# A change to a kernel

A Trainium2 kernel in raw Bass. Each change is traced through the code before it is run; then its result is given, and at the end why.

## The inputs

From the reference program:

~~~python
D_MODEL = 1024
BATCH = 1
SEQ = 512
DEPTH = 1
SSM_WIDTH = 512
SSM_GROUP = 16
SSM_GROUPS = SSM_WIDTH // SSM_GROUP
SSM_STATE = 64
DT_MIN = 0.001
DT_MAX = 0.1
N_HEADS = 8
N_KV_HEADS = 2
HEAD_DIM = 64
Q_PER_KV = N_HEADS // N_KV_HEADS
ATTN_WIDTH = N_HEADS * HEAD_DIM
KV_WIDTH = N_KV_HEADS * HEAD_DIM
WINDOW = 128
BLOCK = 128
SPLITS = (SSM_WIDTH,
          SSM_WIDTH + ATTN_WIDTH,
          SSM_WIDTH + ATTN_WIDTH + KV_WIDTH,
          SSM_WIDTH + ATTN_WIDTH + 2 * KV_WIDTH,
          SSM_WIDTH + ATTN_WIDTH + 2 * KV_WIDTH + D_MODEL)
IN_COLS = SSM_WIDTH + ATTN_WIDTH + 2 * KV_WIDTH + 2 * D_MODEL
N_GROUPS = 4
EXPERTS_PER_GROUP = 4
N_EXPERTS = N_GROUPS * EXPERTS_PER_GROUP
TOP_K = 2
D_EXPERT = 256
EPS = 1e-6
NEG = -1e30
kernel_name = "hybrid_s5_swa_sink_hmoe"
~~~

The reference program's inputs, by name, type and shape:

~~~text
x: float32 [1, 512, 1024]
norm_mix: float32 [1, 1024]
w_in: float32 [1, 1024, 3328]
ssm_lam_re: float32 [1, 32, 64]
ssm_lam_im: float32 [1, 32, 64]
ssm_log_dt: float32 [1, 32]
ssm_b_re: float32 [1, 32, 64, 16]
ssm_b_im: float32 [1, 32, 64, 16]
ssm_c_re: float32 [1, 32, 16, 64]
ssm_c_im: float32 [1, 32, 16, 64]
ssm_d: float32 [1, 512]
w_ssm_glu_val: float32 [1, 512, 1024]
w_ssm_glu_gate: float32 [1, 512, 1024]
q_norm: float32 [1, 64]
k_norm: float32 [1, 64]
attn_sinks: float32 [1, 8]
w_attn_up: float32 [1, 512, 1024]
w_out: float32 [1, 1024, 1024]
norm_ffn: float32 [1, 1024]
w_coarse: float32 [1, 1024, 4]
w_fine: float32 [1, 1024, 16]
w_expert_up: float32 [1, 16, 1024, 512]
w_expert_down: float32 [1, 16, 256, 1024]
~~~

## The kernel

This version passes the check below. Parts that the changes do not touch are left out, as marked.

~~~python
import math
from contextlib import ExitStack
import concourse.bass as bass
from concourse import mybir
F32 = mybir.dt.float32
F32R = mybir.dt.float32r
I32 = mybir.dt.int32
U32 = mybir.dt.uint32
ALU = mybir.AluOpType
ACT = mybir.ActivationFunctionType
AX_X = mybir.AxisListType.X
P = 128
# ... lines 13 to 19 left out
def hybrid_layer(nc, x, norm_mix, w_in, lam_re, lam_im, log_dt, b_re, b_im, c_re, c_im, d_skip,
                 w_glu_val, w_glu_gate, q_norm, k_norm, sinks, w_attn_up, w_out, norm_ffn,
                 w_coarse, w_fine, w_up, w_down, out):
    SEQ, D = x.shape[1], x.shape[2]
    DC = D // P
    TT = SEQ // P
    SSM_W = d_skip.shape[1]
    CT_ = SSM_W // P
# ... lines 28 to 33 left out
    TCH = 2 * GCH
    HEADS, HD = sinks.shape[1], q_norm.shape[1]
    KVH = 2
    QPK = HEADS // KVH
    AW = HEADS * HD
    KW = KVH * HD
    NG = w_coarse.shape[2]
    NE = w_fine.shape[2]
    EPG = NE // NG
    DE = w_down.shape[2]
# ... lines 44 to 50 stand in the diff
    y_rows = nc.dram_tensor("y_rows", [NE * CAP, D], F32, kind="Internal").ap()
    y_all = nc.dram_tensor("y_all", [NE * SEQ, D], F32, kind="Internal").ap()
    with ExitStack() as ctx:
# ... lines 54 to 57 left out
        SLOT = DC * 512
        DOWN = 2 * D
        SSM_FLOATS = 2 * 512 + 2 * 512 + 2 * SPC * (SUB + 1) * TCH + 512 + 2 * 512 + 2 * 512 + 2 * 512 + 6 * 512
        PIECE = DC * 256
        sizes = dict(raw=2 * PIECE, pair=4 * PIECE, ht=2 * SLOT, uz=CT_ * 512, qy=4 * 512, gs=SLOT, ga=SLOT, u4=ST * CH,
                     att=3 * 1024, v=TT * KW, kt=KVH * SEQ, ssm=max(SSM_FLOATS, 4 * DOWN + 6 * 256))
        arena_at = (nc.sbuf_base + 31) // 32 * 32
# ... lines 65 to 67 left out
        at, off = {}, 0
# ... lines 69 to 77 left out
            return v
        def rounded(name, where, start, shape):
            return nc.alloc_sbuf_tensor_at(name, shape, F32R, offset=arena_at + 4 * (at[where] + start))
        raw = [part("raw", s * PIECE, PIECE) for s in range(2)]
# ... lines 82 to 87 stand in the diff
        m_low = rounded("m_low", "ga", 0, [P, DC, SEQ])
        down = [part("ssm", s * DOWN, DOWN, k=2, n=D) for s in range(2)]
        up_high = [rounded(f"up_high{s}", "gs", s * SLOT, [P, SLOT]) for s in range(2)]
        down_high = [rounded(f"down_high{s}", "ssm", (2 + s) * DOWN, [P, DOWN]) for s in range(2)]
        down_low = [rounded(f"down_low{s}", "ssm", s * DOWN, [P, DOWN]) for s in range(2)]
# ... lines 93 to 96 left out
        x2 = part("uz", 0, SLOT, t=TT, d=D)
# ... lines 98 to 100 left out
        zT = part("uz", 0, CT_ * 512, c=CT_, t=SEQ)
        qT = part("qy", 0, 4 * 512, h=4, t=SEQ)
# ... lines 103 to 141 left out
        pick = [rounded(f"pick{i}", "att", 1280 + 512 * i, [P, TT, CAP])[:] for i in range(2)]
        gath = [part("pair", D * i, D) for i in range(2 * TT)]
        ident = sb("ident", [P, P])
        before = sb("before", [P, P])
        ones = sb("ones", [P, P])
        slot_no = sb("slot_no", [P, CAP])
# ... lines 148 to 177 left out
        tg = rounded("tg", "att", 1024, [P, NE, TT, 4])
        pos = sb("pos", [P, NE, TT])
# ... lines 180 to 182 left out
        idx_all = sb("idx_all", [P, NE], U32)
        gate_all = sb("gate_all", [P, NE])
# ... lines 185 to 189 left out
        pj = [bank("pj0"), bank("pj1")]
        tp = [bank("tp0"), bank("tp1")]
        sc = [bank("sc0"), bank("sc1")]
# ... lines 193 to 202 left out
        zy_high, zy_low = sem("zy_high"), sem("zy_low")
        m_high_done, m_low_done = sem("m_high_done"), sem("m_low_done")
# ... lines 205 to 210 left out
        pj_full, tp_full = sem("pj_full"), sem("tp_full")
# ... lines 212 to 218 left out
        pT_done, av_done = sem("pT_done"), sem("av_done")
# ... lines 220 to 226 left out
        z_sq, z_arg, z_th, z_done = (sem(n) for n in ("z_sq", "z_arg", "z_th", "z_done"))
        mg_full, mg_act, mg_free, merged_done = (sem(n) for n in ("mg_full", "mg_act", "mg_free", "merged_done"))
        x2_done = sem("x2_done")
# ... lines 230 to 234 left out
        pick_done, idx_full, idx_done = (sem(n) for n in ("pick_done", "idx_full", "idx_done"))
# ... lines 236 to 269 left out
        n_pj, n_tp = len(pj_order), len(tp_order)
# ... lines 271 to 276 left out
                 [("in", G0 + 256 * i) for i in range(DC)] + [("merge", P * m) for m in range(DC)] + \
                 [("out", 256 * i) for i in range(D // 256)]
# ... lines 279 to 285 stand in the diff
        ring = [part(name, o, SLOT) for name, o in (places[split_place(P_OUT + e)] for e in range(4))]
        up_low = [rounded(f"up_low{e}", *places[split_place(P_OUT + e)], [P, SLOT]) for e in range(4)]
        def piece_size(n):
            return 3 * 512 if pieces[n][0] == "merge" else PIECE
        def piece_used(eng, n):
            if n < P_QKV:
                eng.wait_ge(pj_full, pj_order.index(("u", 2 * n + 1)) + 1)
            elif n < P_G:
                eng.wait_ge(pj_full, pj_order.index(("qkv", TT * (n - P_QKV + 1) - 1)) + 1)
            elif n < P_M:
                eng.wait_ge(pj_full, pj_order.index(("gate", 2 * (n - P_G) + 1)) + 1)
# ... lines 297 to 303 stand in the diff
            else:
                eng.wait_ge(low_done_v, on_dve.index(n) + 1)
        def piece_loads(n):
            return sum(16 * (3 if pieces[j][0] == "merge" else 1) for j in range(n % 2, n + 1, 2))
        def split_high(n):
# ... lines 309 to 314 left out
            nc.scalar.activation(w_high[split_place(n)][:, 0:z], raw[n % 2][:, 0:z], ACT.Copy).then_inc(high_done, 1)
        def split_low(eng, n):
            eng.wait_ge(high_done, n + 1)
            z = piece_size(n)
            s = split_place(n)
            eng.tensor_tensor(w_low[s][:, 0:z], raw[n % 2][:, 0:z], w_high[s][:, 0:z].bitcast(F32), ALU.subtract
                              ).then_inc(low_done_p if n in on_pool else low_done_v, 1)
        def half(h):
            return slice(h * SLOT // 2, (h + 1) * SLOT // 2)
        def piece_w(n, /, **dims):
# ... lines 325 to 330 stand in the diff
            return part("att", (m % 2) * 1536, 1536, f=3, t=SEQ)
        def bc(v, shape):
            return v.broadcast_to(shape)
# ... lines 334 to 336 left out
        def _(sp):
            for t in range(TT):
                sp.dma_start(x_in[:, t, :], x[0, t * P:(t + 1) * P, :]).then_inc(x_loaded[t], 16)
            def load_piece(n):
                kind, c0 = pieces[n]
# ... lines 342 to 344 left out
                if kind == "merge":
                    v = raw[n % 2][:, 0:1536].rearrange("p (f k n) -> p f k n", f=3, k=4)
                    for f, w in enumerate((w_glu_gate, w_glu_val, w_attn_up)):
                        sp.dma_start(v[:, f], w[0, :, c0:c0 + P].rearrange("(k p) n -> p k n", p=P)).then_inc(done, 16)
                else:
                    w = w_in if kind == "in" else w_out
                    sp.dma_start(raw[n % 2].rearrange("p (k n) -> p k n", k=DC),
                                 w[0, :, c0:c0 + 256].rearrange("(k p) n -> p k n", p=P)).then_inc(done, 16)
# ... lines 353 to 358 left out
            for f, m in enumerate((c_re, c_im)):
                sp.dma_start(c_raw[:, f], m[0].rearrange("(c g) h p -> (g h) c p", c=CT_)).then_inc(small_loaded, 16)
# ... lines 361 to 369 left out
            sp.wait_ge(uT_done, CT_)
            for j in range(SUB):
                for q in range(SPC):
                    sp.dma_start(u4[j * TCH:(j + 1) * TCH, q::SPC, :],
# ... lines 374 to 380 stand in the diff
            for e in range(2):
                sp.dma_start(down[e], w_down[0, e].rearrange("(k p) n -> p k n", p=P)).then_inc(down_loaded[e], 16)
            for e in range(4):
                piece_used(sp, P_OUT + e)
# ... lines 385 to 407 left out
            for t in range(TT):
                sp.wait_ge(sum_done, t + 1)
                sp.dma_start(out[0, t * P:(t + 1) * P, :], x2[:, t, :]).then_inc(out_stored, 16)
# ... lines 411 to 416 left out
        def _(g):
# ... lines 418 to 429 left out
            def inverse_root(dst, src, width, ready, n, done):
                g.wait_ge(ready, n)
                g.tensor_tensor(dst, src, half_col[:, 0:width], ALU.pow).then_inc(done, 1)
# ... lines 433 to 452 left out
            def rotations(c):
# ... lines 454 to 461 left out
                while m < CH // 2:
# ... lines 463 to 478 left out
                    g.tensor_tensor(Ec[:, :, m + 1:2 * m], tq[:, 0], tq[:, 1], ALU.subtract)
                    link(g.tensor_tensor(Es[:, :, m + 1:2 * m], tq[:, 2], tq[:, 3], ALU.add))
                g.sem_inc(e_done, 1)
            g.wait_ge(rot_done, 1)
# ... lines 483 to 489 stand in the diff
                rotations(c)
                split_low(g, P_G + 2 * c + 1)
# ... lines 492 to 495 left out
            def gather(e2, e, n_free):
                if n_free is not None:
                    g.wait_ge(xt_full, n_free)
                g.tensor_copy(idx[:, e2:e2 + 1], idx_all[:, bass.ds(e, 1)]).then_inc(idx_taken, 1)
# ... lines 500 to 507 left out
            def low_down(e2, e):
                g.wait_ge(down_high_done, e + 1)
                g.tensor_tensor(down_low[e2][:], down[e2].rearrange("p k n -> p (k n)"), down_high[e2][:].bitcast(F32), ALU.subtract
                                ).then_inc(down_low_done, 1)
            g.wait_ge(idx_done, 1)
            gather(0, 0, None)
            gather(1, 1, None)
            g.wait_ge(idx_done, 2)
# ... lines 516 to 521 stand in the diff
                    low_down(1 - r, i * 2 + (r + 1))
            for e in range(NE - 3, NE):
# ... lines 524 to 531 left out
            with g.If(over > 0):
# ... lines 533 to 540 left out
                g.dma_start(y_all[0:NE * CAP, :], y_rows).then_inc(o_copy, 16)
# ... lines 542 to 549 left out
        def _(act):
# ... lines 551 to 566 left out
            for n in range(2 * TT):
# ... lines 568 to 570 left out
                act.activation(h_high[:, 4 * f:4 * f + 4, t * P:(t + 1) * P], tp[b][:].rearrange("p (k n) -> p k n", k=4),
                               ACT.Copy).then_inc(h_high_done, 1)
                if n in (TT - 1, 2 * TT - 1):
                    split_high(n // TT)
            for c in range(CT_):
                n, b, _ = uses(pj_order, ("u", c))
                act.wait_ge(pj_full, n + 1)
                act.activation(uT[:, c].rearrange("p j n -> p n j"), pj[b][:].rearrange("p (n j) -> p n j", j=SUB),
                               ACT.Copy).then_inc(pj_free[b], 1)
# ... lines 580 to 583 left out
            for j in range(3 * TT):
                n, b, _ = uses(pj_order, ("qkv", j))
                W = KW if j < TT else 2 * KW
                act.wait_ge(pj_full, n + 1)
                if j >= 2:
                    act.wait_ge(qk_norm, j - 1)
                act.activation(qk_sq[j % 2][:, 0:W // HD, :], pj[b][:, 0:W], ACT.Square).then_inc(qk_evac, 1)
                if j < TT:
                    act.activation(v_tok[:, j, :], pj[b][:, KW:2 * KW], ACT.Copy).then_inc(v_done, 1)
# ... lines 593 to 598 stand in the diff
                    act.wait_ge(pj_full, n + 1)
                    dst = ts_gate[:, i, :] if i < DC else ta_gate[:, i - DC, :]
                    act.activation(dst, pj[b][:], ACT.Tanh, scale=0.5).then_inc(pj_free[b], 1)
                    if i % 2 == 0:
                        split_high(P_G + 1 + i // 2)
                    act.wait_ge(pj_free[b], used + 1)
                    act.sem_inc(gates_done, 1)
                if i % 4 == 0 and i < 2 * DC:
# ... lines 607 to 609 left out
                    for f in range(2):
                        n, b, _ = uses(tp_order, ("w", c, f))
                        act.wait_ge(tp_full, n + 1)
                        act.activation(w1T[:, f], tp[b][:], ACT.Copy).then_inc(tp_free[b], 1)
# ... lines 614 to 628 left out
                if i % 2 == 0 and i >= 2:
                    a = i // 2 - 1
                    n, b, _ = uses(pj_order, ("av", a))
                    act.wait_ge(pj_full, n + 1)
                    blk, kv = a // KVH, a % KVH
                    act.activation(qT[:, 2 * kv:2 * kv + 2, blk * P:(blk + 1) * P],
                                   pj[b][:, 0:2 * P].rearrange("p (h q) -> p h q", h=2), ACT.Copy).then_inc(pj_free[b], 1)
                    act.wait_ge(pj_free[b], uses(pj_order, ("av", a))[2] + 1)
                    act.sem_inc(av_done, 1)
                if i % 2 == 0 and i < 2 * DC:
                    a = i // 2
                    W = 2 * P if a >= KVH else P
# ... lines 641 to 646 left out
                if i % 2 == 1:
                    a = i // 2
                    if a:
                        act.wait_ge(pj_full, uses(pj_order, ("av", a - 1))[0] + 1)
                    for f in range(2 if a >= KVH else 1):
                        n, b, _ = uses(tp_order, ("pt", a, f))
                        act.wait_ge(tp_full, n + 1)
                        act.activation(pT[:, f], tp[b][:], ACT.Copy).then_inc(tp_free[b], 1)
                        act.wait_ge(tp_free[b], uses(tp_order, ("pt", a, f))[2] + 1)
                        act.sem_inc(pT_done, 1)
                if i % 4 == 3:
# ... lines 658 to 680 stand in the diff
                if m:
                    merged_high(m - 1)
            merged_high(DC - 1)
            for n in range(P_OUT + 1, NP):
                split_high(n)
            for t in range(TT):
                act.wait_ge(x2_done, NOUT * (t + 1))
                act.activation(part("att", t % 2 * D, D), x2[:, t, :], ACT.Square, accum_out=ssq[:, TT + t:TT + t + 1]).then_inc(sq_done, 1)
# ... lines 689 to 693 left out
            def high_up(e4, e, rnd, h):
# ... lines 695 to 698 left out
                act.activation(up_high[e4 % 2][:, half(h)], ring[e4][:, half(h)], ACT.Copy).then_inc(up_high_done, 1)
            def high_down(e4, e, rnd):
# ... lines 701 to 703 left out
                act.activation(down_high[e4 % 2][:], down[e4 % 2].rearrange("p k n -> p (k n)"), ACT.Copy).then_inc(down_high_done, 1)
            def high_rows(e4, e):
                for f in range(2):
                    act.wait_ge(xt_full, e * 2 + (f + 1))
                    act.activation(xt_high[e4 % 2][:, 4 * f:4 * f + 4, :], tp[f][:].rearrange("p (k n) -> p k n", k=4),
                                   ACT.Copy).then_inc(xt_high_done, 1)
            def high_act(e4, e):
                act.wait_ge(at_full, e + 1)
                act.activation(at_high[e4 % 2][:], sc[1][:, 0:2 * P].rearrange("p (k n) -> p k n", k=2), ACT.Copy).then_inc(at_high_done, 1)
            def rows_out(e4, e, n_store):
# ... lines 714 to 717 left out
                for h in range(2):
                    act.activation(y_out[b][:, h * 512:(h + 1) * 512], mb[h][:], ACT.Copy,
                                   scale=gate_all[:, bass.ds(e, 1)]).then_inc(y_scaled, 1)
                act.wait_ge(y_scaled, (e + 1) * 2)
                act.dma_start(y_rows[bass.ds(e * CAP, CAP), :], y_out[b]).then_inc(y_stored[b], 16)
            def step(r, e, rnd, before=True, two_before=True, last=False):
# ... lines 724 to 732 left out
                act.activation(th_e[r % 2], pj[r % 2][:, 0:DE], ACT.Tanh, scale=0.5).then_inc(th_done, 1)
# ... lines 734 to 757 left out
            with act.If(over > 0):
                for b in range(2):
                    act.wait_ge(y_stored[b], 8 * NE)
                with act.Fori(0, MORE) as j:
                    with act.Fori(0, NE) as e:
                        act.wait_ge(o_up, j * NE + e + 1)
                        act.activation(th_e[0], pj[0][:, 0:DE], ACT.Tanh, scale=0.5).then_inc(o_th, 1)
# ... lines 765 to 774 left out
        def _(v):
# ... lines 776 to 784 left out
            tt, ts, stt = v.tensor_tensor, v.tensor_scalar, v.scalar_tensor_tensor
# ... lines 786 to 945 left out
            def qk_turned(j):
# ... lines 947 to 949 left out
                src = tp[b][:, 0:2 * P].rearrange("p (h n) -> p h n", h=2)
# ... lines 951 to 957 left out
            def input_weights(c):
                s0 = slice(c * SPC, (c + 1) * SPC)
                if c:
                    v.wait_ge(tp_full, uses(tp_order, ("w", c - 1, 1))[0] + 1)
                br, bi = Bre[:, s0], Bim[:, s0]
                mark(v.tensor_copy(w1[:, 0, :, SUB - 1, :], br))
                mark(v.tensor_copy(w1[:, 1, :, SUB - 1, :], bi))
                for i in range(SUB - 1):
                    a, b_ = (bc(pw[:, f, SUB - 1 - i, s0].rearrange("p (s o) -> p s o", o=1), [P, SPC, TCH]) for f in range(2))
                    cmul((w1[:, 0, :, i, :], w1[:, 1, :, i, :]), (br, bi), (a, b_), lambda k: lt(k))
                settle()
                v.sem_inc(w1_done, 1)
            lt = lambda k: small_t[:, k]
            def output_weights(c):
                s0 = slice(c * SPC, (c + 1) * SPC)
                if c:
                    v.wait_ge(y_full, c)
                cr, cn = Cre[:, s0], Cim[:, s0]
                mark(v.tensor_copy(CLre[:, :, 0, :], cr))
                mark(v.tensor_copy(CLim[:, :, 0, :], cn))
                for j in range(1, SUB + 1):
                    a, b_ = (bc(pw[:, f, j, s0].rearrange("p (s o) -> p s o", o=1), [P, SPC, TCH]) for f in range(2))
                    mark(tt(lt(0), cr, a, ALU.mult))
                    mark(tt(lt(1), cn, b_, ALU.mult))
                    mark(tt(lt(2), cn, a, ALU.mult))
                    mark(tt(lt(3), cr, b_, ALU.mult))
                    settle()
                    mark(tt(CLre[:, :, j, :], lt(0), lt(1), ALU.add))
                    mark(tt(CLim[:, :, j, :], lt(2), lt(3), ALU.subtract))
                    settle()
                v.sem_inc(cl_done, 1)
            def softmax(a):
                blk, kv = a // KVH, a % KVH
                W = 2 * P if blk else P
                p_ = probs[a % 2]
                k0 = 2 * P - W
                if a >= 2:
                    v.wait_ge(tp_full, uses(tp_order, ("pt", a - 2, 1 if (a - 2) >= KVH else 0))[0] + 1)
# ... lines 996 to 1008 left out
                tt(st(2), snk, st(0), ALU.subtract).then_inc(m_ready, 1)
# ... lines 1010 to 1016 left out
            def scan_tile(c):
                v.wait_ge(bu_full, c + 1)
                v.wait_ge(e_done, c + 1)
                if c:
                    v.wait_ge(z_done, c)
                X, Y = (mb[i][:].rearrange("p (q n) -> p q n", q=SPC) for i in range(2))
# ... lines 1023 to 1043 left out
                mark(tt(Sre[:, :, 1:CH], tb[0][:, :, L], tb[2][:, :, L], ALU.subtract))
                settle()
                mark(tt(tb[0][:, :, L], wr, Es[:, :, L], ALU.mult))
                mark(tt(tb[2][:, :, L], wi, Ec[:, :, L], ALU.mult))
                settle()
# ... lines 1049 to 1063 stand in the diff
                    f1.rearrange("p (j n) -> p j n", j=SUB), ALU.add, ALU.mult).then_inc(z_done, 1)
            for j in range(3 * TT):
                qk_variance(j)
                if j >= 1:
# ... lines 1068 to 1086 stand in the diff
                    scan_tile(i // 4)
                if i % 4 == 2 and i // 4 + 1 < CT_:
# ... lines 1089 to 1101 stand in the diff
                settle()
                v.sem_inc(m_low_done, 1)
            v.wait_ge(gates_done, 2 * DC)
            for m in range(DC):
                G, V, A = merge_banks(m)
# ... lines 1107 to 1109 left out
                v.wait_ge(mg_full, 3 * (m + 1))
# ... lines 1111 to 1115 left out
                stt(t3[:, 1, :], t3[:, 1, :], 0.25, t3[:, 2, :], ALU.mult, ALU.add).then_inc(merged_done, 1)
                if m:
                    merged_low(m - 1)
            merged_low(DC - 1)
            v.wait_ge(x_again, 16)
# ... lines 1121 to 1131 stand in the diff
                        norm2_turned(t - 1)
            norm2(TT - 1)
            norm2_turned(TT - 1)
            v.wait_ge(lg_full, TT)
            link(v.tensor_copy(lg[:], sc[0][:, 0:TT * (NG + NE)].rearrange("p (t n) -> p t n", t=TT)))
# ... lines 1137 to 1147 left out
            tt(r(0, NG), coarse, bc(col(0), [P, TT, NG]), ALU.subtract).then_inc(r_dve, 1)
# ... lines 1149 to 1164 left out
            tt(s_(6), s_(2), s_(1), ALU.subtract).then_inc(r_dve, 1)
# ... lines 1166 to 1179 left out
            link(v.tensor_copy(tg[:, :, :, 1], ev(r(8))))
            mark(tt(tg[:, :, :, 2], ev(r(8)), tg[:, :, :, 1].bitcast(F32), ALU.subtract))
            settle()
            v.wait_ge(lg_full, TT + 1)
            link(v.tensor_copy(r(10), sc[0][:, 0:TT * NE].rearrange("p (t e) -> p t e", t=TT)))
# ... lines 1185 to 1202 stand in the diff
                    fs = (slice(None), slice(4 * f, 4 * f + 4), slice(None))
                    tt(xt_low[e4 % 2][fs], tp[f][:].rearrange("p (k n) -> p k n", k=4), xt_high[e4 % 2][fs].bitcast(F32),
                       ALU.subtract).then_inc(xt_done, 1)
# ... lines 1206 to 1209 left out
            def low_act(e4, e):
                v.wait_ge(at_high_done, e + 1)
                tt(at_low[e4 % 2][:], sc[1][:, 0:2 * P].rearrange("p (k n) -> p k n", k=2), at_high[e4 % 2][:].bitcast(F32),
                   ALU.subtract).then_inc(at_done, 1)
            def swiglu(e4, e):
                b = e4 % 2
                v.wait_ge(th_done, e + 1)
                stt(a1_e[b], th_e[b], 1.0, pj[b][:, 0:DE], ALU.add, ALU.mult).then_inc(act_done, 1)
                v.wait_ge(act_done, e * 2 + 1)
                stt(act_e[b], a1_e[b], 0.5, pj[b][:, DE:UP_N], ALU.mult, ALU.mult).then_inc(act_done, 1)
            def step(r, e, before=True, last=False):
# ... lines 1221 to 1225 left out
                    low_act((r + 3) % 4, e - 1)
                if not last:
# ... lines 1228 to 1233 stand in the diff
                link(tt(r(9), r(oh), r(10), ALU.mult))
                link(v.tensor_reduce(s_(12), r(9), AX_X, ALU.add))
                link(stt(s_(11), s_(11), float(CAP), s_(12), ALU.mult, ALU.add))
                for j in range(1, MORE + 1):
                    link(ts(s_(13), s_(12), float(j * CAP), float((NE - 1) * CAP), ALU.is_ge, ALU.mult))
# ... lines 1239 to 1242 left out
            v.tensor_scalar(flag[0:1, 0:1], flag_f[0:1, 0:1], float(CAP), None, ALU.is_gt).then_inc(flag_done, 1)
# ... lines 1244 to 1252 left out
            with v.If(over > 0):
                for b in range(2):
                    v.wait_ge(y_stored[b], 8 * NE)
                with v.Fori(0, MORE) as j:
                    ts(pos[:], pos[:], float(-CAP), None, ALU.add).then_inc(o_pos, 1)
                    v.wait_ge(o_pos, j + 1)
                    v.sem_inc(gather_turn, 1)
                    with v.Fori(0, NE) as e:
                        tt(pick[0], bc(slot_no[:].rearrange("p (o n) -> p o n", o=1), [P, TT, CAP]),
                           bc(pos[:, bass.ds(e, 1), :].rearrange("p e (t o) -> p (e t) o", o=1), [P, TT, CAP]),
                           ALU.is_equal).then_inc(o_pick, 1)
                        v.wait_ge(o_idxf, j * NE + e + 1)
                        v.tensor_copy(idx[:, 0:1], sc[0][:, 128:129])
                        v.tensor_reduce(gate[:, 0:1], sc[0][:, 129:131], AX_X, ALU.add).then_inc(o_idx, 1)
# ... lines 1267 to 1271 left out
                        stt(a1_e[0], th_e[0], 1.0, pj[0][:, 0:DE], ALU.add, ALU.mult).then_inc(o_act, 1)
                        v.wait_ge(o_act, (j * NE + e) * 2 + 1)
                        stt(act_e[0], a1_e[0], 0.5, pj[0][:, DE:UP_N], ALU.mult, ALU.mult).then_inc(o_act, 1)
# ... lines 1275 to 1284 left out
        def _(pe):
# ... lines 1286 to 1291 left out
            for t in range(TT):
                pe.wait_ge(xn_done, t + 1)
                for f in range(2):
                    b = fill(tp_order, tp_free, ("h", t, f))
# ... lines 1296 to 1306 stand in the diff
                low_ready(pe, n)
            both = lambda hl, *ix: tuple(x[(slice(None),) + ix] for x in hl)
            h_hl = (h_high, h_low)
            for b in range(2):
                pe.wait_ge(tp_free[b], TT)
            for c in range(CT_):
# ... lines 1313 to 1316 left out
                c0 = c % 2 * P
                product(pj[b][:], [(both(w, k, slice(c0, c0 + P)), both(h_hl, k, slice(None))) for k in range(DC)]
                        ).then_inc(pj_full, 1)
# ... lines 1320 to 1332 left out
            def turn_qk(j):
                pe.wait_ge(qk_norm, j + 1)
                b = fill(tp_order, tp_free, ("qkt", j))
                for k in range(2):
                    ins = pe.transpose(tp[b][:, k * P:(k + 1) * P],
                                       qk_nrm[j % 4][:, 2 * k:2 * k + 2, :].rearrange("p h d -> p (h d)"), ident[:])
                ins.then_inc(tp_full, 1)
            for j in range(3 * TT):
# ... lines 1341 to 1343 left out
                b = fill(pj_order, pj_free, ("qkv", j))
                tok = slice(j % TT * P, (j % TT + 1) * P)
# ... lines 1346 to 1353 stand in the diff
                t0 = blk * P
                pe.wait_ge(qT_done, 3 * TT)
# ... lines 1356 to 1372 left out
            def values(a):
# ... lines 1374 to 1385 left out
                ins.then_inc(pj_full, 1)
# ... lines 1387 to 1393 left out
            def own_inputs(c):
                pe.wait_ge(cl_done, c + 1)
                b = fill(tp_order, tp_free, ("k", c))
                for q in range(SPC):
                    s = c * SPC + q
                    dst = tp[b][0:TCH, q * P:(q + 1) * P]
# ... lines 1400 to 1412 left out
            def chunk_outputs(c):
# ... lines 1414 to 1416 left out
                for q in range(SPC):
                    dst = yb[:, :, q * TCH:(q + 1) * TCH]
                    pe.matmul(dst, u4[:, c * SPC + q, :], toep[:, q, :], start=q == 0, stop=False, skip_group_check=True)
                for q in range(SPC):
                    dst = yb[:, :, q * TCH:(q + 1) * TCH]
# ... lines 1422 to 1430 left out
            for i in range(2 * DC + 1):
                if i < 2 * DC:
                    if i % 2 == 0:
                        piece_ready(P_G + i // 2)
                    w = piece_w(P_G + i // 2, k=DC, n=256)
                    b = fill(pj_order, pj_free, ("gate", i))
# ... lines 1437 to 1442 stand in the diff
                    turn_input_weights(i // 4)
                if i % 4 == 1:
# ... lines 1445 to 1451 left out
                    turn_probs(i // 2)
# ... lines 1453 to 1471 stand in the diff
                if t:
# ... lines 1473 to 1486 left out
            for t in range(TT):
                for p_ in range(NOUT):
                    if t == 0:
# ... lines 1490 to 1499 stand in the diff
                        router(t - 1)
# ... lines 1501 to 1505 left out
            pe.matmul(sc[0][:, 0:TT * NE], before[:], flat(6), start=True, stop=False)
# ... lines 1507 to 1518 stand in the diff
                for f in range(2):
# ... lines 1520 to 1524 left out
            def up(e4, e):
# ... lines 1526 to 1529 left out
                for h in range(2):
# ... lines 1531 to 1534 left out
                    for k in range(h * DC // 2, (h + 1) * DC // 2):
                        xs, ws = both((xt_high[e4 % 2], xt_low[e4 % 2]), k), both(w, k)
# ... lines 1537 to 1548 left out
            def down_(e4, e):
# ... lines 1550 to 1554 left out
                for h in range(2):
                    ins = product(mb[h][:], [(both((at_high[e4 % 2], at_low[e4 % 2]), k), both(w, k, slice(h * 512, (h + 1) * 512)))
                                             for k in range(2)])
# ... lines 1558 to 1563 stand in the diff
                    n4 = (e4 + 1) % 4
                    turn_rows(n4, e + 1, (rnd if e4 < 3 else rnd + 1) * 32 + (16 * (n4 // 2) + 16))
# ... lines 1566 to 1572 stand in the diff
            with pe.Fori(0, NE // 4 - 2) as i:
                for r in range(4):
                    step(r, i * 4 + (r + 4), i + 1)
            for e in range(NE - 4, NE):
                step(e % 4, e, e // 4, last=e == NE - 1)
# ... lines 1578 to 1614 left out
_OUTS = [((1, 512, 1024), 'float32')]
def kernel(**inputs):
# ... lines 1617 to 1631 left out
    got = tuple(r.results[0][f"out_{i}_dram"] for i in range(len(_OUTS)))
    return got[0]
~~~

## The check

Each version is built for the chip and then run in the instruction-level simulator with its race detector on. The run must end, and the outputs must be finite and agree with the reference within bounds. A version can fail by a data race, a semaphore race, a deadlock, NaN or inf, wrong values, a read of memory that it has not written, or a refusal by the build. The simulator fills memory that was never written with NaN and refuses most reads of bytes that still belong to an earlier tile. The race detector takes semaphore waits and drains, with what follows from them, as order. Queue order serves between TensorE's matmuls and transposes, except in the row-tile case below; on another engine it does not order a compute instruction's write after an earlier compute instruction's read, whatever the distance. It also counts as data races, when nothing orders them, two engines on one PSUM bank and 32-partition quadrant, reads included; two matmuls from different row tiles of one tiling mode into one bank and quadrant; and two Pool instructions in which different Q7 cores both read or both write the same 16 partitions, the cores being counted from each operand's start partition. A wait on an engine's compute instruction covers its earlier compute instructions. Most reads of SBUF or PSUM bytes last written under another tensor's name are refused, padding included.

## Change 1, to the kernel above

~~~diff
--- before.py
+++ after.py
@@ -44,7 +44,7 @@
     UP_N = 2 * DE
     CAP = P
     MORE = SEQ // CAP - 1
-    EARLY = 2
+    LISTS = [0, 2, NE // 2, NE]
     NQ = 2 * KVH * QPK // 2
     assert CH == P and TCH * SUB == P and SPC * TCH == P and HD * 2 == P and UP_N == 512
     h2_rows = nc.dram_tensor("h2_rows", [SEQ, D], F32, kind="Internal").ap()
@@ -82,6 +82,8 @@
         places = [("pair", 0), ("pair", 2 * PIECE), ("ht", 0), ("ht", 2 * PIECE)]
         w_high = [rounded(f"w_high{s}", name, o, [P, PIECE]) for s, (name, o) in enumerate(places)]
         w_low = [rounded(f"w_low{s}", name, o + PIECE, [P, PIECE]) for s, (name, o) in enumerate(places)]
+        pair_ht = nc.alloc_sbuf_tensor_at("pair_ht", [P, 2, 2, 2, PIECE], F32R, offset=arena_at + 4 * at["pair"])
+        out_high, out_low = pair_ht[:, :, :, 0], pair_ht[:, :, :, 1]
         h_high = rounded("h_high", "ht", 0, [P, DC, SEQ])
         h_low = rounded("h_low", "ht", SLOT, [P, DC, SEQ])
         m_high = rounded("m_high", "gs", 0, [P, DC, SEQ])
@@ -279,7 +281,7 @@
         NP = len(pieces)
         P_U, P_QKV, P_G, P_M, P_OUT = 0, 2, 5, 5 + DC, 5 + 2 * DC
         NOUT = NP - P_OUT
-        on_pool = [n for n in range(NP) if n == 0 or P_G <= n < P_M]
+        on_pool = [n for n in range(NP) if n == 0 or P_G < n < P_M]
         on_dve = [n for n in range(NP) if n not in on_pool]
         def split_place(n):
             return n % 2 if n < P_OUT + 2 else 2 + n % 2
@@ -297,7 +299,7 @@
             elif n < P_OUT:
                 eng.wait_ge(mg_full, 3 * (n - P_M + 1))
             else:
-                eng.wait_ge(pj_full, n_pj + NOUT * (TT - 1) + n - P_OUT + 1)
+                eng.wait_ge(pj_full, n_pj + NOUT * (TT - 1) + (n - P_OUT) // 2 * 2 + 2)
         def low_ready(eng, n):
             if n in on_pool:
                 eng.wait_ge(low_done_p, on_pool.index(n) + 1)
@@ -325,6 +327,10 @@
             z = piece_size(n)
             pat = "p (%s) -> p %s" % (" ".join(dims), " ".join(dims))
             return [w[split_place(n)][:, 0:z].rearrange(pat, **dims) for w in (w_high, w_low)]
+        def zy_parts(dst):
+            early = slice(0, SEQ - P)
+            return [(dst[:, 0:CT_ - 1, :], zT[:, 0:CT_ - 1, :]), (dst[:, CT_:, early], qT[:, :, early]),
+                    (dst[:, CT_:, SEQ - P:], qT[:, :, SEQ - P:]), (dst[:, CT_ - 1, :], zT[:, CT_ - 1, :])]
         def merge_banks(m):
             return [pj[0], sc[0], mb[0]] if m % 2 == 0 else [pj[1], sc[1], mb[1]]
         def merge_tmp(m):
@@ -374,7 +380,7 @@
                                  uT[q * TCH:(q + 1) * TCH, :, j, :]).then_inc(u4_loaded, 16)
             for n in range(4, NP):
                 if n == P_OUT:
-                    sp.wait_ge(zy_low, 2)
+                    sp.wait_ge(zy_low, 4)
                     sp.dma_start(ffn_gain, norm_ffn[0:1, :].broadcast_to([P, D])).then_inc(ffn_gain_loaded, 16)
                     sp.dma_start(x2[:, :, :], x[0].rearrange("(t p) d -> p t d", p=P)).then_inc(x_again, 16)
                 load_piece(n)
@@ -483,7 +489,6 @@
             rotations(0)
             for j in range(3 * TT):
                 inverse_root(qrs[:, j, :], qss[:, j, :], 4, qk_var, j + 1, qk_rstd)
-            split_low(g, P_G)
             split_low(g, P_G + 1)
             for c in range(1, CT_):
                 split_low(g, P_G + 2 * c)
@@ -516,6 +521,7 @@
             gather(0, 2, 2)
             gather(1, 3, 4)
             low_down(0, 0)
+            g.wait_ge(idx_done, 3)
             with g.Fori(0, NE // 2 - 2) as i:
                 for r in range(2):
                     gather(r, i * 2 + (r + 4), i * 4 + 2 * (r + 3))
@@ -593,6 +599,10 @@
                 act.activation(qk_raw[j % 2][:, 0:W // HD, :], pj[b][:, 0:W], ACT.Copy).then_inc(pj_free[b], 1)
                 if j % TT == 0:
                     split_high(P_QKV + 1 + j // TT)
+            def high_zy(n, ready, count):
+                act.wait_ge(ready, count)
+                dst, src = zy_parts(h_high)[n]
+                act.activation(dst, src, ACT.Copy).then_inc(zy_high, 1)
             for i in range(2 * DC + 1):
                 if i < 2 * DC:
                     n, b, used = uses(pj_order, ("gate", i))
@@ -658,23 +668,25 @@
                     c = i // 4
                     act.wait_ge(y_full, c + 1)
                     act.activation(tb[0], mb[0][:], ACT.Copy).then_inc(y_evac, 1)
+                    if c == CT_ - 1:
+                        piece_used(act, P_M - 1)
+                        high_zy(0, z_done, CT_ - 1)
                 if i % 4 == 0 and i >= 4:
                     c = i // 4 - 1
                     act.wait_ge(yv_done, c + 1)
                     act.activation(tb[2], tb[1], ACT.Square).then_inc(z_sq, 1)
+                    if c == CT_ - 1:
+                        high_zy(1, av_done, NQ - KVH)
                     act.wait_ge(z_arg, c + 1)
                     act.activation(tb[2], tb[2], ACT.Tanh, scale=GELU_IN).then_inc(z_th, 1)
-            act.wait_ge(av_done, NQ)
-            piece_used(act, P_M - 1)
-            act.activation(h_high[:, 4:8, :], qT, ACT.Copy).then_inc(zy_high, 1)
-            act.wait_ge(z_done, CT_)
-            act.activation(h_high[:, 0:4, :], zT, ACT.Copy).then_inc(zy_high, 1)
+            high_zy(2, av_done, NQ)
+            high_zy(3, z_done, CT_)
             def merged_high(m):
                 act.wait_ge(merged_done, m + 1)
                 act.activation(m_high[:, m, :], merge_tmp(m)[:, 1, :], ACT.Copy).then_inc(m_high_done, 1)
             for m in range(DC):
                 split_high(P_M + m + 1)
-                act.wait_ge(mg_full, 3 * m + 1)
+                act.wait_ge(mg_full, 3 * m + 2)
                 if m >= 2:
                     act.wait_ge(mg_free, m - 1)
                 act.activation(merge_tmp(m)[:, 0, :], merge_banks(m)[0][:], ACT.Tanh, scale=0.25).then_inc(mg_act, 1)
@@ -1049,15 +1061,23 @@
                 mark(tt(Sim[:, :, 1:CH], tb[0][:, :, L], tb[2][:, :, L], ALU.add))
                 settle()
                 v.sem_inc(S_done, 1)
+            def low_zy(n):
+                v.wait_ge(zy_high, n + 1)
+                dst, src = zy_parts(h_low)[n]
+                tt(dst, src, zy_parts(h_high)[n][0].bitcast(F32), ALU.subtract).then_inc(zy_low, 1)
             def gelu(c):
                 v.wait_ge(z_full, c + 1)
                 uc = uT[:, c].rearrange("p j n -> p (j n)")
                 f1, f2 = (tb[i].rearrange("p q n -> p (q n)") for i in (1, 2))
                 stt(f1, uc, d_col[:, c:c + 1], mb[1][:], ALU.mult, ALU.add).then_inc(yv_done, 1)
+                if c == CT_ - 1:
+                    low_zy(0)
                 v.wait_ge(z_sq, c + 1)
                 link(ts(f2, f2, GELU_CUBE, 1.0, ALU.mult, ALU.add))
                 v.wait_ge(yv_done, c + 1)
                 tt(f2, f2, f1, ALU.mult).then_inc(z_arg, 1)
+                if c == CT_ - 1:
+                    low_zy(1)
                 v.wait_ge(z_th, c + 1)
                 v.wait_ge(u4_loaded, 16 * SUB * SPC)
                 stt(zT[:, c, :].rearrange("p (n j) -> p j n", j=SUB), f2.rearrange("p (j n) -> p j n", j=SUB), 1.0,
@@ -1068,19 +1088,18 @@
                     qk_normalise(j - 1)
                 if j >= 3:
                     qk_turned(j - 3)
-                if j % TT == 0 and j // TT < 2:
+                if j % TT == 0:
                     split_low(v, P_QKV + 1 + j // TT)
-                if j == 2:
-                    input_weights(0)
-                if j == TT + 2:
-                    output_weights(0)
             qk_turned(3 * TT - 3)
             qk_normalise(3 * TT - 1)
+            input_weights(0)
             for j in range(3 * TT - 2, 3 * TT):
                 qk_turned(j)
             for i in range(2 * DC + 1):
                 if i % 2 == 0 and i < 2 * DC:
                     softmax(i // 2)
+                if i == 0:
+                    output_weights(0)
                 if i % 4 == 0 and i >= 4:
                     gelu(i // 4 - 1)
                 if i % 4 == 1:
@@ -1089,13 +1108,10 @@
                     input_weights(i // 4 + 1)
                 if i % 4 == 3 and i // 4 + 1 < CT_:
                     output_weights(i // 4 + 1)
-            v.wait_ge(av_done, NQ)
-            v.wait_ge(zy_high, 1)
-            tt(h_low[:, 4:8, :], qT, h_high[:, 4:8, :].bitcast(F32), ALU.subtract).then_inc(zy_low, 1)
-            v.wait_ge(zy_high, 2)
-            v.wait_ge(z_done, CT_)
-            tt(h_low[:, 0:4, :], zT, h_high[:, 0:4, :].bitcast(F32), ALU.subtract).then_inc(zy_low, 1)
-            split_low(v, P_M)
+                if i == 2 * DC - 1:
+                    split_low(v, P_M)
+            low_zy(2)
+            low_zy(3)
             def merged_low(m):
                 v.wait_ge(m_high_done, m + 1)
                 mark(tt(m_low[:, m, :], merge_tmp(m)[:, 1, :], m_high[:, m, :].bitcast(F32), ALU.subtract))
@@ -1121,11 +1137,16 @@
             for t in range(TT):
                 for p_ in range(NOUT):
                     n = NOUT * t + p_
-                    v.wait_ge(pj_full, n_pj + n + 1)
-                    xs = x2[:, t, p_ * 256:(p_ + 1) * 256]
-                    stt(xs, pj[n % 2][:, 0:256], 0.5, xs, ALU.mult, ALU.add).then_inc(x2_done, 1)
                     if t == 0 and p_ + 1 < NOUT:
                         split_low(v, P_OUT + p_ + 1)
+                    xs = x2[:, t, p_ * 256:(p_ + 1) * 256]
+                    if t == 0:
+                        v.wait_ge(pj_full, n_pj + n + 1)
+                        got = pj[n % 2][:, 0:256]
+                    else:
+                        v.wait_ge(pj_full, n_pj + NOUT * t + p_ // 2 * 2 + 2)
+                        got = pj[p_ // 2][:, (1 - p_ % 2) * 256:(2 - p_ % 2) * 256]
+                    stt(xs, got, 0.5, xs, ALU.mult, ALU.add).then_inc(x2_done, 1)
                     if t and p_ == 0:
                         norm2(t - 1)
                     if t and p_ == NOUT // 2:
@@ -1185,18 +1206,20 @@
             link(ts(r(7), r(6), -float(4 * SEQ), float(4 * SEQ), ALU.mult, ALU.add))
             tt(pos[:].rearrange("p e t -> p t e"), r(10), r(7), ALU.add).then_inc(route_done, 1)
             v.wait_ge(route_done, 1)
-            for e in range(NE):
-                if e >= 2:
-                    v.wait_ge(idx_full, e - 1)
-                tt(pick[e % 2], bc(slot_no[:].rearrange("p (o n) -> p o n", o=1), [P, TT, CAP]),
-                   bc(pos[:, e, :].rearrange("p (t o) -> p t o", o=1), [P, TT, CAP]), ALU.is_equal).then_inc(pick_done, 1)
-                if e in (EARLY + 1, NE - 1):
-                    k = 0 if e < NE - 1 else 1
-                    lo, hi = (0, EARLY) if k == 0 else (EARLY, NE)
-                    v.wait_ge(idx_full, hi)
-                    got = sc[k][:, 128:128 + 4 * (hi - lo)].rearrange("p (e n) -> p e n", n=4)
-                    v.tensor_copy(idx_all[:, lo:hi], got[:, :, 0])
-                    v.tensor_reduce(gate_all[:, lo:hi], got[:, :, 1:3], AX_X, ALU.add).then_inc(idx_done, 1)
+            def fill_lists(k):
+                lo, hi = LISTS[k], LISTS[k + 1]
+                for e in range(lo, hi):
+                    if e >= 2:
+                        v.wait_ge(idx_full, e - 1)
+                    tt(pick[e % 2], bc(slot_no[:].rearrange("p (o n) -> p o n", o=1), [P, TT, CAP]),
+                       bc(pos[:, e, :].rearrange("p (t o) -> p t o", o=1), [P, TT, CAP]), ALU.is_equal).then_inc(pick_done, 1)
+                v.wait_ge(idx_full, hi)
+                c0 = 128 + 64 * (k // 2)
+                got = sc[k % 2][:, c0:c0 + 4 * (hi - lo)].rearrange("p (e n) -> p e n", n=4)
+                v.tensor_copy(idx_all[:, lo:hi], got[:, :, 0])
+                v.tensor_reduce(gate_all[:, lo:hi], got[:, :, 1:3], AX_X, ALU.add).then_inc(idx_done, 1)
+            fill_lists(0)
+            fill_lists(1)
             def low_rows(e4, e):
                 for f in range(2):
                     v.wait_ge(xt_high_done, e * 2 + (f + 1))
@@ -1228,6 +1251,7 @@
                     low_rows(n4, e + 1)
                     low_up(n4, e + 1, 1)
             low_rows(0, 0)
+            fill_lists(2)
             for k, oh in enumerate((3, 5)):
                 link(tt(r(8), r(oh), bc(e_no[:].rearrange("p (o n) -> p o n", o=1), [P, TT, NE]), ALU.mult))
                 link(v.tensor_reduce(s_(11), r(8), AX_X, ALU.add))
@@ -1296,11 +1320,11 @@
                     for k in range(4):
                         ins = pe.transpose(tp[b][:, k * P:(k + 1) * P], xn[:, t, (4 * f + k) * P:(4 * f + k + 1) * P], ident[:])
                     ins.then_inc(tp_full, 1)
-            def product(dst, terms):
+            def product(dst, terms, first=True, last=True):
                 for i, ((sh, sl), (mh, ml)) in enumerate(terms):
-                    pe.matmul(dst, sh, mh, start=i == 0, stop=False)
+                    pe.matmul(dst, sh, mh, start=first and i == 0, stop=False)
                     pe.matmul(dst, sh, ml, start=False, stop=False)
-                    ins = pe.matmul(dst, sl, mh, start=False, stop=i == len(terms) - 1)
+                    ins = pe.matmul(dst, sl, mh, start=False, stop=last and i == len(terms) - 1)
                 return ins
             def piece_ready(n):
                 pe.wait_ge(high_done, n + 1)
@@ -1346,8 +1370,6 @@
                 product(pj[b][:, 0:256], [(both(h_hl, k, tok), both(w, k, slice(None))) for k in range(DC)]).then_inc(pj_full, 1)
                 if j >= 2:
                     turn_qk(j - 2)
-            for j in range(3 * TT - 2, 3 * TT):
-                turn_qk(j)
             def scores(a):
                 blk, kv = a // KVH, a % KVH
                 W = 2 * P if blk else P
@@ -1437,6 +1459,9 @@
                     c0 = i % 2 * P
                     product(pj[b][:], [(both(w, k, slice(c0, c0 + P)), both(h_hl, k, slice(None))) for k in range(DC)]
                             ).then_inc(pj_full, 1)
+                if i == 0:
+                    for j in range(3 * TT - 2, 3 * TT):
+                        turn_qk(j)
                 if i % 4 == 0 and i >= 4:
                     turn_outputs(i // 4 - 1)
                 if i % 4 == 0 and i < 2 * DC:
@@ -1453,19 +1478,17 @@
                 if i % 2 == 0 and i >= 2:
                     values(i // 2 - 1)
             pe.wait_ge(gates_done, 2 * DC)
-            pe.wait_ge(z_done, CT_)
-            pe.wait_ge(av_done, NQ)
             pe.wait_ge(sc_read, NQ)
-            pe.wait_ge(zy_low, 2)
             for m in range(DC):
                 if m >= 2:
                     pe.wait_ge(mg_free, m - 1)
                 piece_ready(P_M + m)
                 w = piece_w(P_M + m, f=3, k=4, n=P)
-                for f, (dst, k0) in enumerate(zip(merge_banks(m), (0, 0, 4))):
+                for f, dst, k0 in ((2, merge_banks(m)[2], CT_), (0, merge_banks(m)[0], 0), (1, merge_banks(m)[1], 0)):
+                    if m == 0:
+                        pe.wait_ge(zy_low, 3 if f == 2 else 4)
                     product(dst[:], [(both(w, f, k, slice(None)), both(h_hl, k0 + k, slice(None))) for k in range(4)]
                             ).then_inc(mg_full, 1)
-            pe.wait_ge(m_low_done, DC)
             m_hl = (m_high, m_low)
             def turn_norm2(t):
                 pe.wait_ge(n2_done, t + 1)
@@ -1490,10 +1513,21 @@
                         piece_ready(P_OUT + p_)
                     w = piece_w(P_OUT + p_, k=DC, n=256)
                     n = NOUT * t + p_
-                    if n >= 2:
-                        pe.wait_ge(x2_done, n - 1)
-                    product(pj[n % 2][:, 0:256], [(both(m_hl, k, slice(t * P, (t + 1) * P)), both(w, k, slice(None))) for k in range(DC)]
-                            ).then_inc(pj_full, 1)
+                    tok = slice(t * P, (t + 1) * P)
+                    if t == 0:
+                        if n >= 2:
+                            pe.wait_ge(x2_done, n - 1)
+                        for k in range(DC):
+                            if n == 0:
+                                pe.wait_ge(m_low_done, k + 1)
+                            ins = product(pj[n % 2][:, 0:256], [(both(m_hl, k, tok), both(w, k, slice(None)))],
+                                          k == 0, k == DC - 1)
+                        ins.then_inc(pj_full, 1)
+                    elif p_ % 2 == 0:
+                        pe.wait_ge(x2_done, n - 1 if n == NOUT else n - 2)
+                        w2 = [x[:, p_ // 2].rearrange("p s (k n) -> p s k n", k=DC) for x in (out_high, out_low)]
+                        product(pj[p_ // 2][:].rearrange("p (s n) -> p s n", s=2),
+                                [(both(m_hl, k, tok), both(w2, slice(None), k, slice(None))) for k in range(DC)]).then_inc(pj_full, 2)
                     if t and p_ == NOUT // 2 - 1:
                         turn_norm2(t - 1)
                     if t and p_ == NOUT - 1:
@@ -1507,12 +1541,15 @@
             pe.matmul(sc[0][:, 0:TT * NE], ones[:], flat(7), start=False, stop=True).then_inc(lg_full, 1)
             pe.matmul(mb[0][:, 0:NE], ones[:], cnt[:], start=True, stop=True).then_inc(lg_full, 1)
             pe.wait_ge(route_done, 1)
-            for e in range(NE):
-                k = 0 if e < EARLY else 1
-                c0 = 128 + 4 * (e - EARLY * k)
+            def place_lists(lo, hi):
+                for e in range(lo, hi):
+                    place_list(e)
+            def place_list(e):
+                k = sum(e >= lo for lo in LISTS[1:])
+                c0 = 128 + 64 * (k // 2) + 4 * (e - LISTS[k])
                 pe.wait_ge(pick_done, e + 1)
                 for t in range(TT):
-                    ins = pe.matmul(sc[k][:, c0:c0 + 4], pick[e % 2][:, t, :], tg[:, e, t, :], start=t == 0, stop=t == TT - 1)
+                    ins = pe.matmul(sc[k % 2][:, c0:c0 + 4], pick[e % 2][:, t, :], tg[:, e, t, :], start=t == 0, stop=t == TT - 1)
                 ins.then_inc(idx_full, 1)
             def turn_rows(e4, e, n_rows):
                 pe.wait_ge(gathered[e4 % 2], n_rows)
@@ -1558,6 +1595,9 @@
                 ins.then_inc(dn_full, 1)
             def step(e4, e, rnd, first=False, last=False):
                 up(e4, e)
+                if first:
+                    pe.wait_ge(idx_done, 2)
+                    place_lists(LISTS[2], NE)
                 if not first:
                     turn_act(e4, e - 1)
                 if not last:
@@ -1566,7 +1606,7 @@
                 if not first:
                     p4 = (e4 + 3) % 4
                     down_(p4, e - 1)
-            pe.wait_ge(idx_done, 2)
+            place_lists(0, LISTS[2])
             turn_rows(0, 0, 16)
             for e in range(4):
                 step(e, e, 0, first=e == 0)
~~~

### Trace

**1. Hunks in order.**
- `EARLY` becomes `LISTS = [0, 2, 8, 16]`, taking NE = 16 from the inputs.
- New tensor `pair_ht` `[P,2,2,2,PIECE]` F32R sits at `at["pair"]`, with views `out_high` and `out_low`.
- `on_pool` loses P_G.
- `piece_used` for out pieces waits in pairs.
- `zy_parts` cuts the zT/qT copy into four. SP waits `zy_low` 4.
- Pool drops `split_low(g, P_G)` and adds `idx_done` 3.
- ACT gets `high_zy`, and its merge wait becomes `3*m+2`.
- DVE gets `low_zy`, moved weight builders, moved splits, paired reads of `pj`, and `fill_lists`.
- PE gets `product(first, last)`, late `turn_qk`, merge order 2,0,1, per-k `m_low_done`, paired out products, and `place_lists` partly inside step 0.

**2. Low splits.** Does the DVE count still match? P_G = 5, P_M = 13, P_OUT = 21, NP = 25. DVE at j = 0, 4, 8 now does pieces 3, 4, 5. ACT does `split_high(P_QKV + 1 + j // TT)` for the same pieces. Pool does 6, then 7,8, 9,10, 11,12, matching `P_G < n < P_M`. `split_low(v, P_M)` at i = 15 needs `high_done` 14, which ACT's `split_high(P_G + 1 + i // 2)` gives at i = 14. The orders agree.

**3. Late turn_qk.** PE's gate 0 needs piece 5, split by DVE at j = 8. After its loop DVE has `qk_turned(9)` and `qk_normalise(11)` to pass before `input_weights(0)`, and PE's `turn_qk(j - 2)` reached 9 in its own loop. `input_weights(0)` waits for no PE work when c = 0. PE then turns 10 and 11, and DVE reads them. No cycle appears in the printed lines; the order lists are left out.

**4. zy pieces.** At i = 15 ACT issues `y_evac`, then `piece_used(act, P_M - 1)`, which is gate 15, so `h_high` and `h_low` are no longer read. `high_zy(0)` needs `z_done` 3, given by gelu(2) at i = 12. In gelu(3), `yv_done` precedes `low_zy(0)`, so ACT's Square can start. `high_zy(1)` needs `av_done` 6, which ACT itself has passed. `low_zy(1)` comes after `z_arg`, and ACT increments `zy_high` to 2 before waiting on that `z_arg`. Parts 2 and 3 follow in order, giving `zy_low` 4. This is free of cycles.

**5. Merge.** PE writes order 2,0,1, so the A bank counts 3m+1, G 3m+2 and V 3m+3. ACT reads G after `3 * m + 2`; DVE waits `3 * (m + 1)`. For m = 0 the A product uses qT, chunks 4 to 7, covered by `zy_low` 3 (parts 1 and 2); G and V wait 4. The dropped `z_done` and `av_done` waits follow from `zy_high`, which waits on both. The order holds.

**6. First out product.** Can n = 0 write `pj[0]` while merge m = 6 is still read? `piece_ready(P_OUT)` requires `high_done` 22, whose ACT instruction at m = 7 comes after ACT's Tanh of `merge_banks(6)[0]`. A wait on an engine's compute instruction covers its earlier compute instructions. n = 1 writes `pj[1]` only after `m_low_done` 8. `start` is set only at k = 0 and `stop` only at k = 7, so there is one accumulation group, in keeping with the Trainium skill's PSUM page, where only the group's first matmul clears the written bits.

**7. Paired products, indices.** `split_place` gives pieces 21, 22, 23, 24 places 1, 0, 3, 2. In `pair_ht`, dimension 1 picks pair or ht, dimension 2 the half, dimension 3 high or low. "pair" is 4 PIECE and "ht" is 2 SLOT = 4 PIECE, so the shape spans both if they are adjacent (the `at` fill is left out). Half 0 holds the odd p_, and DVE reads column `(1 - p_ % 2) * 256`, which fits. Output is 2 x 256 = 512 fp32, one bank. Bank frees: n = 4 waits 3 (pj[0] read by n = 0, 2); n = 6 waits 4; n = 8 waits 6. All cover the reads. `then_inc(pj_full, 2)` gives 6 after t = 1's first pair, matching `NOUT * t + 2`. The skill overview says compute semaphores step by 1; whether the builder refuses 2 is not shown.

**8. Paired products, ownership.** Who writes the bytes under the name `pair_ht`? It is made by its own `nc.alloc_sbuf_tensor_at("pair_ht", ...)`. Its only uses are the views `out_high, out_low = pair_ht[:, :, :, 0], pair_ht[:, :, :, 1]`, read at
`w2 = [x[:, p_ // 2].rearrange(...) for x in (out_high, out_low)]`.
The writers are `nc.scalar.activation(w_high[split_place(n)][:, 0:z], ...)` and `eng.tensor_tensor(w_low[s][:, 0:z], ...)`. Those are separate tensors named `w_high0`, `w_low0` and so on, from `rounded`. At t = 0 PE reads them through `piece_w`, under the writers' names. At t = 1, p_ = 0, the matmul's moving operand reads the same bytes as `pair_ht`, last written as `w_high0`, `w_high1` and then `w_low0`, `w_low1`. No printed line writes through `pair_ht`. The check refuses most reads of bytes last written under another tensor's name.

**9. Is that exempted by existing aliasing?** `up_low` shares bytes with `ring`, and `down_low` with `down`. Each low tensor is first written under its own name by a subtraction and only then read under it. `bitcast` keeps the tensor. No printed line reads across names, so nothing shows an exception. Step 8 stands.

**10. Lists.** `fill_lists(0)` and `(1)` fill experts 0–1 in `sc[0]` and 2–7 in `sc[1]`. PE's `place_lists(0, 8)` feeds them. In step 0 PE waits `idx_done` 2 before writing experts 8–15 into `sc[0]` at column 192, so DVE's earlier reads of that bank are over. `turn_act` on `sc[1]` comes later still. DVE reaches `fill_lists(2)` after `low_rows(0, 0)`, which of PE's work needs `turn_rows(0, 0, 16)`, issued before, and waits on ACT's `high_rows` for those rows. Pool gathers 0–3, all below 8, then waits `idx_done` 3 before expert 4 onward. No cycle and no bank clash.

**11. Weighing.** Synchronisation and arithmetic survive the trace. The one fault found is on every schedule: the first t = 1 out product reads `pair_ht`, whose bytes belong to `w_high*` and `w_low*`. The step of 2 on `pj_full` is a lesser doubt about the build. The forecast is a refused read in the simulator.

Verdict before the run: it reads memory that it has not written, or goes out of bounds (chance of passing: 13 in 100).

### Result

The version read memory that it had not written, or went out of bounds.

~~~text
RuntimeError: Attempt to read data for sbuf tensor pair_ht_57 (id: 16) accessed memory that's potentially conflicting with
  - w_high0_49 (line 80, 
~~~

## Trying a fix

Step 8 found this fault: the message refuses a read under `pair_ht_57` of bytes owned by `w_high0_49`, allocated at line 80, and is cut there. The repair must give all eight split buffers, low ones included, one name for writers and readers; their definitions suffice.

~~~diff
--- before.py
+++ after.py
@@ -81,7 +81,7 @@
         raw = [part("raw", s * PIECE, PIECE) for s in range(2)]
         places = [("pair", 0), ("pair", 2 * PIECE), ("ht", 0), ("ht", 2 * PIECE)]
-        w_high = [rounded(f"w_high{s}", name, o, [P, PIECE]) for s, (name, o) in enumerate(places)]
-        w_low = [rounded(f"w_low{s}", name, o + PIECE, [P, PIECE]) for s, (name, o) in enumerate(places)]
         pair_ht = nc.alloc_sbuf_tensor_at("pair_ht", [P, 2, 2, 2, PIECE], F32R, offset=arena_at + 4 * at["pair"])
+        w_high = [pair_ht[:, s // 2, s % 2, 0, :] for s in range(4)]
+        w_low = [pair_ht[:, s // 2, s % 2, 1, :] for s in range(4)]
         out_high, out_low = pair_ht[:, :, :, 0], pair_ht[:, :, :, 1]
         h_high = rounded("h_high", "ht", 0, [P, DC, SEQ])
~~~

Splits now write through `pair_ht`, so both the `piece_w` reads and the paired products find their own name. Places 0 to 3 keep their offsets, likely with `ht` directly behind `pair`, and out pieces fill all of PIECE. The `h_high` bytes are rewritten by the last splits before the paired reads. The main risk is a fault hidden later: `fill_lists(2)` waits on PE's first expert step, whose low weights may be split in left-out lines after it. That keeps the chance moderate. Chance of passing: 72 in 100.

The patched version passed the check.

The run confirms that all readers of the split weights now read under the name that last wrote the bytes; it was not run on a chip. With "ht" behind "pair", a guess at left-out lines, every address and wait is as before, so the patch only quiets the check while the program does the same. It gives up no overlap and no part of the change. The feared wait at `fill_lists(2)` did not block this run.

## Why change 1 failed

The deciding rule is the check's own: most reads of SBUF or PSUM bytes last written under another tensor's name are refused. Before the change the printed PE reads of the split pieces went through `piece_w`, under the writers' names. For the pair half the address matches, and `piece_ready` at t = 0 already ordered the reads after the writes, so there the checker alone objects. A chip was not run. The ht half matches only if "ht" follows "pair".

The trace in hindsight. The forecast was right, and step 8 decided it; step 9 looked for an exempting cross-name read and found none printed. Recounted: places 1, 0, 3, 2 for pieces 21 to 24, waits 3, 4 and 6 at n = 4, 6 and 8, and `zy_low` 4. The patched version keeps `then_inc(pj_full, 2)`, so the doubt in step 7 about a refusal by the build is settled. It also keeps the reordered lists and merge, which therefore pass this check. The adjacency of "pair" and "ht" in step 7, the order lists in step 3, and the no-cycle close in step 10 (the waits inside `up` and the place of `low_up`) rested on left-out lines.

To carry over. When a change adds a second SBUF tensor over bytes that existing tensors write, check for each read, under the new name or an old one, that the last write of its bytes was under the name that reads; equal addresses and correct semaphores do not satisfy this checker.
